# A change to a kernel

A Trainium2 kernel in raw Bass. Each change is traced through the code before it is run; then its result is given, and at the end why.

## The inputs

From the reference program:

~~~python
D_MODEL = 1024
BATCH = 1
SEQ = 512
DEPTH = 1
CHUNK = 64
N_META = 16
Q_BLOCK = 128
EPS = 1e-6
NEG_INF = -1e30
ROPE_BASE = 10000.0
FOX_HEADS = 8
FOX_HEAD_DIM = D_MODEL // (2 * FOX_HEADS)
FOX_WIDTH = FOX_HEADS * FOX_HEAD_DIM
MLA_HEADS = 8
MLA_NOPE_DIM = 64
MLA_ROPE_DIM = 32
MLA_V_DIM = D_MODEL // (2 * MLA_HEADS)
MLA_Q_RANK = D_MODEL // 4
MLA_KV_RANK = D_MODEL // 8
MLA_QK_DIM = MLA_NOPE_DIM + MLA_ROPE_DIM
MLA_WIDTH = MLA_HEADS * MLA_V_DIM
D_MIX = FOX_WIDTH + MLA_WIDTH
IN_SPLITS = (FOX_WIDTH, FOX_WIDTH, FOX_WIDTH, FOX_HEADS, FOX_WIDTH,
             MLA_Q_RANK, MLA_KV_RANK, MLA_ROPE_DIM, MLA_WIDTH)
D_IN = sum(IN_SPLITS)
CTX_LEN = 256
GRID_W = 64
D_MIX_2 = D_MODEL
HEAD_DIM = 64
ATT_HEADS = 8
ATT_KV_HEADS = 2
GQA_GROUP = ATT_HEADS // ATT_KV_HEADS
D_ATT = ATT_HEADS * HEAD_DIM
D_ATT_KV = ATT_KV_HEADS * HEAD_DIM
ATT_SCALE = HEAD_DIM ** -0.5
ROPE_THETA = 10000.0
ROPE_PAIRS = HEAD_DIM // 4
RWKV_HEADS = 8
RWKV_HEAD = 64
D_DECAY_LORA = 64
def setup_inputs(seed=0):
    out = dict(first_inputs(seed))
    for name, value in second_inputs(seed + 1).items():
        if name != "x":
            out[name + "_2"] = value
    return out
def setup_inputs(seed=0):
    import zlib
    import numpy as np
    out = dict(_drawn_inputs(seed))
    spreads = {}
    factors = {'q_norm': 4.3,
     'kv_norm': 2.828,
     'ctx_2': 4.161,
     'c_ctx_2': 3.316,
     'b_ada_2': 7.604,
     'q_gain_2': 8.0,
     'k_gain_2': 8.0,
     'decay_up_2': 8.0,
     'iclr_a0_2': 5.594,
     'iclr_up_2': 3.306,
     'k_k_2': 3.521,
     'k_a_2': 3.224,
     'lnx_g_2': 8.0,
     'lnx_b_2': 54.134,
     'ln1_b_2': 2.947,
     'ln2_b_2': 2.918}
    for name, (base, spread) in spreads.items():
        noise = np.random.default_rng([zlib.crc32(name.encode()), seed]).standard_normal(out[name].shape)
        drawn = base * np.exp(spread * noise) if base else spread * noise
        out[name] = __import__('jax').numpy.asarray(drawn.astype(out[name].dtype))
    for name, factor in factors.items():
        out[name] = (out[name] * factor).astype(out[name].dtype)
    return out
~~~

## The kernel

This version passes the check below. Parts that the changes do not touch are left out, as marked.

~~~python
from contextlib import ExitStack
import concourse.bass as bass
from concourse import mybir
F32 = mybir.dt.float32
ALU = mybir.AluOpType
ACT = mybir.ActivationFunctionType
AX = mybir.AxisListType.X
P = 128
D = 1024
KT = D // P
SEQ, META, CTX = 512, 16, 256
QT = SEQ // P
# ... lines 13 to 21 left out
EPS1, LN_EPS, GN_EPS, L2_EPS = 1e-6, 1e-5, 64e-5, 1e-12
# ... lines 23 to 41 left out
VEC = {}
_at = 0
for _name, _w in (("norm_pre", 8), ("q_norm", 2), ("kv_norm", 1), ("b_f", 1), ("cvec", 16), ("b_ada", 48),
                  ("mu", 14), ("w0", 8), ("a0", 8), ("k_k", 4), ("k_a", 4), ("r_k", 4), ("lnx_g", 4), ("lnx_b", 4)):
# ... lines 46 to 61 stand in the diff
    ("cqT", 2 * 528, PROJ1, MLAPREP), ("ckvT", 528, PROJ1, MLAPREP), ("krT", 528, PROJ1, MLAPREP),
    ("qrow", 4 * 768, MLAPREP, MLAPREP), ("rtmp", 2 * 512, MLAPREP, MLAPREP), ("krow", 5 * 32, PROJ1, PROJ1), ("ktmp", 256, PROJ1, PROJ1),
# ... lines 64 to 70 stand in the diff
    ("gqT", 8 * 512, QTURN, GQA), ("gkT", TOK2, QTURN, GQA),
    ("raw", 2 * 772, PROJ2, QTURN), ("nbr", 2 * 770, PROJ2, QTURN),
    ("rT", 4 * SEQ, PROJ2, RWPOST), ("kT", 4 * TOK2, PROJ2, RWPOST), ("vT", 4 * TOK2, PROJ2, RWPOST),
    ("wal", TOK2, PROJ2, RWKV), ("gl", TOK2, PROJ2, RWPOST),
    ("mixT2", 4 * 512, GQA, ROUTE),
    ("kkT", 4 * TOK2, PROJ2, RWKV), ("kksq", 4 * TOK2, PROJ2, PROJ2), ("kkn", TOK2, PROJ2, QTURN),
    ("lora", 2 * 512, GQA, RWKV), ("gateup", 512, GQA, RWPOST), ("scanc", NSCANC, GQA, RWKV),
    ("yacc", 4 * 512, RWKV, RWPOST), ("scan", N_SCAN * 512, RWKV, RWPOST), ("rwT", 4 * 512, RWPOST, ROUTE),
# ... lines 79 to 150 left out
def unit_list(w):
# ... lines 152 to 168 left out
            units += [rows(w["exp_w_gate_2"][0, e], n), rows(w["exp_w_up_2"][0, e], n)]
        else:
            units += [rows(w["exp_w_down_2"][0, e], n) for n in range(2)]
# ... lines 172 to 183 stand in the diff
    "pe_stage": (
        "gt1_rep gt2_rep aff_turned rank_turned ").split(),
}
def slot_of(n):
    return n % 4 if n < FIRST2 else (n - FIRST2) % 4
def emptied(n):
    return JOBS[n][3], sum(j[3] == JOBS[n][3] for j in JOBS[:n + 1])
def program(nc, w, out):
    at, top = place()
    with ExitStack() as ctx:
        arena = ctx.enter_context(nc.sbuf_tensor("arena", [P, top], F32))
# ... lines 195 to 198 left out
        def sem(name):
            if name not in sems:
                sems[name] = ctx.enter_context(nc.semaphore(name))
            return sems[name]
        def stage(name):
            return sem(next(k for k, v in STAGES.items() if name in v))
        def after(name):
            return stage(name), next(v.index(name) + 1 for v in STAGES.values() if name in v)
        def T(name, lo=0, n=None, p=(0, P)):
            off, size = at[name]
            assert lo + (size - lo if n is None else n) <= size, name
            return arena[p[0]:p[1], off + lo:off + (size if n is None else lo + n)]
# ... lines 211 to 223 left out
        def bank(b, lo=0, n=BANK, p=(0, P)):
            return PS[p[0]:p[1], b * BANK + lo:b * BANK + lo + n]
        def bc(ap, n):
            return ap.unsqueeze(2).broadcast_to([ap.shape[0], ap.shape[1], n])
# ... lines 228 to 241 left out
        st_sum, st_nmean, st_ss, st_var, st_std, st_rstd, st_nb = (small(6) for _ in range(7))
# ... lines 243 to 254 left out
        def phase_end(e):
            e.drain()
            e.sem_inc(sem("phase_left"), 1)
            phase_n[e] = phase_n.get(e, 0) + 1
            e.wait_ge(sem("phase_left"), 4 * phase_n[e])
        def chain(e, name):
            n = [0]
            def link(ins):
                n[0] += 1
                ins.then_inc(sem(name), 1)
                e.wait_ge(sem(name), n[0])
                return ins
# ... lines 267 to 275 left out
        def last_read(i):
            if i < U_UP:
                name, j = PROJ1_UNITS[i]
                last = (name, j) if name == "ada" else ("cmeta", 0) if name == "cqkv" else ("fmeta", 0) if name == "fv" else (name, 3)
                return sem("job_done"), [n for n, a in enumerate(JOBS) if a[1:3] == last][0] + 1
# ... lines 281 to 287 left out
            return sem("job_done"), [n for n, j in enumerate(JOBS) if j[1:3] == LAST_OF_UNIT[i]][0] + 1
        @block.sync
        def _(sp):
            sp.dma_start(C("ident"), w["consts"][:, 0:P]).then_inc(sem("ident_loaded"), 16)
# ... lines 292 to 300 stand in the diff
                    sp.wait_ge(*last_read(i - RING))
                if i == UNIT_OF["cqkv"]:
                    sp.dma_start(unit(i)[:, :, 416:424], w["w_in"][0][:, 1536:1544].rearrange("(k p) n -> p k n", p=P))\
                        .then_inc(sem("flog_loaded"), 16)
                sp.dma_start(unit(i)[:, :, 0:416] if i == UNIT_OF["cqkv"] else unit(i), src).then_inc(loaded(i)[0], 16)
            for x, (src, _, _) in enumerate(units[U_EXP:]):
                slot = XSLOTS[x % XN]
                if x >= XN:
                    sp.wait_ge(*last_read(U_EXP + x - XN))
# ... lines 310 to 316 stand in the diff
            for i, (src, n) in enumerate(srcs):
                if mean:
                    act.wait_ge(sem("nmean_ready"), NMEANS[tag] + i + 1)
                link(act.activation(T(junk, 0, D, (0, n)), src, ACT.Square,
                                    bias=st_nmean[0:n, i:i + 1] if mean else 0.0,
                                    accum_out=st_ss[0:n, i:i + 1]))
            act.sem_inc(stage(f"{tag}_ss"), 1)
            k = len(srcs)
            act.wait_ge(*after(f"{tag}_var"))
            act.activation(st_std[:, 0:k], st_var[:, 0:k], ACT.Sqrt).then_inc(stage(f"{tag}_std"), 1)
        def tile_stats(dve, link, src, i, name):
# ... lines 328 to 330 left out
            dve.tensor_scalar(ln_var[:, i:i + 1], bn_both[:, 1:2], LN_EPS, None, ALU.add)\
                .then_inc(stage(f"{name}_var"), 1)
            dve.wait_ge(*after(f"{name}_std"))
# ... lines 334 to 336 left out
        def tile_root(act, i, name):
            act.wait_ge(*after(f"{name}_var"))
            act.activation(ln_std[:, i:i + 1], ln_var[:, i:i + 1], ACT.Sqrt).then_inc(stage(f"{name}_std"), 1)
# ... lines 340 to 343 left out
        def stats_dve(dve, link, tag, k, mean, eps):
            dve.wait_ge(*after(f"{tag}_ss"))
            dve.tensor_scalar(st_var[:, 0:k], st_ss[:, 0:k], 1.0 / D, eps, ALU.mult, ALU.add)\
                .then_inc(stage(f"{tag}_var"), 1)
            dve.wait_ge(*after(f"{tag}_std"))
            link(dve.reciprocal(st_rstd[:, 0:k], st_std[:, 0:k]))
            if mean:
                dve.wait_ge(sem("nmean_ready"), NMEANS[tag] + k)
                link(dve.tensor_tensor(st_nb[:, 0:k], st_nmean[:, 0:k], st_rstd[:, 0:k], ALU.mult))
# ... lines 353 to 510 left out
        xT = T("xT").rearrange("p (k t) -> p k t", t=528)
        hT = T("hT").rearrange("p (k t) -> p k t", t=TOK2)
        cqT = T("cqT").rearrange("p (k t) -> p k t", t=528)
        cqkv = T("cqkv").rearrange("p (t n) -> p t n", n=424)
        csil = T("csil").rearrange("p (k v) -> p k v", v=32)
        def job_matmuls(pe, name, i, s):
# ... lines 517 to 536 left out
            elif name in ("cq", "ckv"):
                pe.wait_ge(*after("cq_scaled"))
# ... lines 539 to 547 left out
            elif name == "flog":
                pe.wait_ge(sem("slot_dve"), emptied([n for n, j in enumerate(JOBS) if j[1] == "fmeta"][0])[1])
                for t in range(4):
                    pe.transpose(bank(A, t * P, P, (0, 8)), cqkv[:, t, 416:424], ident)
                mm = pe.transpose(bank(B, 0, META, (0, 8)), cqkv[0:META, 4, 416:424], ident[0:META, 0:META])
            elif name in ("fv", "fgate", "cqkv", "mgate"):
                u = unit(UNIT_OF[name])
                n = u.shape[2]
                if name == "cqkv":
                    pe.wait_ge(sem("flog_loaded"), 16)
                first = META if name in ("fgate", "mgate") else 0
                for k in range(KT):
# ... lines 560 to 565 stand in the diff
                        mm = pe.matmul(bank(A, 0, 512, (32 * gp, 32 * gp + 32)), csil[:, 2 * gp + k, :],
                                       u[:, 2 * gp + k, :], start=(k == 0), stop=(k == 1))
            elif name == "adac":
                pe.wait_ge(sem("ada_rows"), i + 1)
                row = T("adarow", i % 2 * 512, 512)
# ... lines 571 to 620 left out
        def jobs_pe(pe, phase, before=None):
            for n, (ph, name, i, _) in enumerate(JOBS):
                if ph != phase:
                    continue
                if (name, i) in FIRST_OF_UNIT:
                    unit_wait(pe, FIRST_OF_UNIT[(name, i)])
                if n >= 4:
                    e, c = emptied(n - 4)
                    pe.wait_ge(sem("slot_dve" if e == "d" else "slot_act"), c)
                if before:
                    before(name, i)
                job_matmuls(pe, name, i, slot_of(n)).then_inc(sem("job_done"), 1)
# ... lines 633 to 722 left out
        def jobs_empty(e, which, phase, after=None):
# ... lines 724 to 736 left out
        ident = C("ident")
        xin = T("xin").rearrange("p (t d) -> p t d", d=D)
        mixT = T("mixT").rearrange("p (k t) -> p k t", t=SEQ)
        xres = T("xres").rearrange("p (t d) -> p t d", d=D)
        ytmp = T("ytmp").rearrange("p (t d) -> p t d", d=D)
        mod = T("mod").rearrange("p (c v) -> p c v", v=2)
        ctxr = T("ctx").rearrange("p (t d) -> p t d", d=D)
        lnx = T("lnx").rearrange("p (t d) -> p t d", d=D)
# ... lines 745 to 761 left out
        SCAN = ("sg", "a", "P", "Ei", "Ev", "Ee", "kd", "alrt0", None, "alrt1", None, "bt", "S", "vN", "R1", "U",
                "AbT", "ArbT", "X", "XT", "Z", "AakT", "ArkT", "bkN", None, "L")
        assert len(SCAN) == N_SCAN
        W = {n: T("scan", i * 512, 512) for i, n in enumerate(SCAN) if n}
        alrt = [T("scan", SCAN.index(f"alrt{b}") * 512, 1024).rearrange("p (a s n) -> p a s n", a=2, n=64)
                for b in range(2)]
        bkN = T("scan", SCAN.index("bkN") * 512, 1024).rearrange("p (a d m) -> p d a m", d=2, a=2)
# ... lines 769 to 771 left out
        def pair(b, half=0):
            return PS[:, 2 * b * BANK:(2 * b + 2) * BANK].rearrange("p (d n) -> p d n", d=2)[:, :, half * 256:
                                                                                            half * 256 + 256]
# ... lines 775 to 780 left out
        def both(name):
            return W[name].rearrange("p (d m) -> p d m", d=2)
# ... lines 783 to 794 left out
        def affine_norm(dve, link, tag, gb, ready=None):
# ... lines 796 to 810 left out
        def rwkv_pe(pe):
# ... lines 812 to 851 left out
            def turned(b, half, src, opens=True):
                for d in range(2):
                    for j2 in range(2):
                        lo = pcol(b, d, half) + j2 * P
                        mm = pe.matmul(PS[:, lo:lo + P], src(d, j2), ident, is_transpose=True, start=(opens and j2 == 0), stop=True,
                                       skip_group_check=True)
                return mm
# ... lines 859 to 864 left out
            def pairs_of(x):
                return lambda d, j2: x[:, d * 256 + j2 * P:d * 256 + j2 * P + P]
# ... lines 867 to 876 left out
            def lora_products(g):
                for d in range(2):
                    tok = step_tok(g, d)
                    for j in range(4):
                        c = (4 * d + j) * 64
                        pe.matmul(bank(6, c, 64), lora[0:64, d, j * P:j * P + P], wal[0:64, tok:tok + 64],
                                  start=True, stop=True)
                        mm = pe.matmul(bank(7, c, 64), lora[64:128, d, j * P:j * P + P], wal[64:128, tok:tok + 64],
                                       start=True, stop=True)
                mm.then_inc(sem("lora_done"), 1)
            lora_products(0)
            def row_op(a):
                return whole(T("scan", SCAN.index("bkN") * 512 + a * 512, 512), B)
            for g in range(12):
                lat = g >= 4
                pe.wait_ge(sem("rt_ready"), g + 1)
                pe.wait_ge(sem("eb_ready"), g + 1)
                two_products(0, "bt", g).then_inc(sem("ab_done"), 1)
                turned(2, 1, values_of(g))
                product(2, 0, A, B, al_of(g), whole(W["bt"], A)).then_inc(sem("an_done"), 1)
# ... lines 897 to 941 stand in the diff
                product(1, 0, A, B, whole(W["L"], A), whole(W["XT"], A)).then_inc(sem("z_done"), 1)
                pe.wait_ge(sem("r1_ready"), g + 1)
                product(0, 1, A, B, whole(W["XT"], A), split(W["R1"], A), clear="bank").then_inc(sem("u_done"), 1)
                if lat:
# ... lines 946 to 948 left out
                product(0, 1, B, B, split(W["X"], B), split(W["U"], B), clear="no").then_inc(sem("u_done"), 1)
                pe.wait_ge(sem("u_ready"), 4 * g + 2)
                product(1, 0, B, B, split(W["X"], B), split(W["U"], B)).then_inc(sem("u_done"), 1)
                pe.wait_ge(sem("u_ready"), 4 * g + 3)
                product(0, 1, B, B, split(W["X"], B), split(W["Z"], B), clear="no").then_inc(sem("u_done"), 1)
# ... lines 954 to 963 left out
            for j in range(4):
# ... lines 965 to 970 left out
                pe.wait_ge(*after("yn_ready"))
# ... lines 972 to 980 left out
            mm.then_inc(stage("gt1_rep"), 1)
# ... lines 982 to 1081 left out
        def rwkv_dve(dve, link):
# ... lines 1083 to 1091 left out
                ins.then_inc(sem("z_in"), 1)
# ... lines 1093 to 1096 left out
                dve.tensor_tensor_scan(W["P"][:, 0:256], C("seg", 0, 256), W["sg"][:, 0:256], 0.0, ALU.mult, ALU.add)
            def other_sums(g):
                dve.tensor_tensor_scan(W["P"][:, 256:512][:, ::-1], C("seg", 256, 256)[:, ::-1],
                                       W["sg"][:, 256:512][:, ::-1], 0.0, ALU.mult, ALU.add)\
# ... lines 1101 to 1121 left out
            for g in range(12):
                lat = g >= 4
                dve.wait_ge(sem("an_done"), g + 1)
                dve.tensor_tensor(W["X"].rearrange("p (s q n) -> p q s n", q=2, n=64), pair4(2), masks("pair0"), ALU.mult).then_inc(sem("x0_masked"), 1)
# ... lines 1126 to 1144 left out
                dve.tensor_tensor(both4("X"), pair4(1), masks("farT"), ALU.mult).then_inc(sem("z_ready"), 1)
# ... lines 1146 to 1148 left out
                dve.tensor_tensor(both("S"), both("S"), pair(1, 1), ALU.add).then_inc(sem("s_summed"), 1)
# ... lines 1150 to 1152 left out
                dve.tensor_tensor(st, st, bc(wcs[g % 2], 64), ALU.mult).then_inc(sem("s_ready"), 1)
# ... lines 1154 to 1164 left out
                dve.scalar_tensor_tensor(out=rk_prod(j), in0=rT[:, j, :], scalar=T("vec", VEC["r_k"][0] + j, 1),
                                         in1=kT[:, j, CTX:TOK2], op0=ALU.mult, op1=ALU.mult)\
# ... lines 1167 to 1174 left out
            dve.tensor_scalar(yvar, yvar, 1.0 / 64, GN_EPS, ALU.mult, ALU.add).then_inc(stage("yvar_ready"), 1)
            dve.wait_ge(*after("ystd_ready"))
            link(dve.reciprocal(yst, ystd))
            dve.tensor_tensor(y3, y3, bc(yst, 64), ALU.mult).then_inc(stage("yn_ready"), 1)
# ... lines 1179 to 1183 left out
                dve.wait_ge(sem("yn_affine"), j + 1)
                link(dve.tensor_tensor(rwT[:, j, :], rwT[:, j, :], W["U"], ALU.add))
                dve.tensor_tensor(rwT[:, j, :], rwT[:, j, :], bank(A + 2), ALU.mult).then_inc(sem("rw_out"), 1)
# ... lines 1187 to 1204 stand in the diff
            jobs_pe(pe, MLAPREP)
            n0 = [n for n, j in enumerate(JOBS) if j[0] == MLAPREP]
            for n in n0[-4:]:
                e, c = emptied(n)
                pe.wait_ge(sem("slot_dve" if e == "d" else "slot_act"), c)
            pe.wait_ge(sem("q_roped"), 4)
            for h in range(H):
                for t in range(4):
                    mm = pe.transpose(bank(h, t * P, P, (0, QK)), qrow[:, t, h * QK:h * QK + QK], ident)
# ... lines 1214 to 1245 left out
            for n in range(len(JOBS) - 4, len(JOBS)):
                pe.wait_ge(sem("slot_act"), emptied(n)[1])
# ... lines 1248 to 1317 left out
            mm.then_inc(stage("gt2_rep"), 1)
# ... lines 1319 to 1321 left out
            pe.wait_ge(*after("aff_ready"))
            for t in range(4):
                mm = pe.transpose(bank(4, t * P, P, (0, EXP)), aff[:, t, :], ident)
            mm.then_inc(stage("aff_turned"), 1)
            pe.wait_ge(*after("rank_ready"))
            for t in range(4):
                mm = pe.transpose(bank(5, t * EXP, EXP), T("ln1", 0, 2048, (0, EXP))[:, 512 + t * P:512 + t * P + P],
                                  ident[0:EXP, 0:EXP])
            mm.then_inc(stage("rank_turned"), 1)
            phase_end(pe)
            experts_pe(pe)
            phase_end(pe)
        @block.scalar
# ... lines 1335 to 1360 stand in the diff
                        n = META if t == 4 else P
                        for lo, w, c in ((0, 256, t), (256, 128, 5 + t)):
                            ins = link(act.activation(T("junk", 0, w, (0, n)), cqkv[0:n, t, lo:lo + w], ACT.Square,
                                                      accum_out=mss[0:n, c:c + 1]))
                    act.sem_inc(stage("mss_ready"), 1)
                if (name, i) == ("fv", 3):
                    act.wait_ge(*after("mvar_ready"))
                    act.activation(mstd, mss, ACT.Sqrt).then_inc(stage("mstd_ready"), 1)
                if (name, i) != ("fgate", 1):
                    return
                act.wait_ge(*after("flog_ready"))
# ... lines 1372 to 1375 left out
                act.activation(lz, lz, ACT.Ln, bias=1.0).then_inc(stage("logf_ready"), 1)
# ... lines 1377 to 1381 left out
            act.wait_ge(sem("slot_act"), sum(j[3] == "a" for j in JOBS if j[0] <= MLAPREP))
# ... lines 1383 to 1390 left out
            def hT_half(i):
                act.wait_ge(sem("h_turned"), i + 1)
                v, A = (1, 6 - 2 * i) if i < 2 else (0, 2 * i - 4)
                for k in range(4):
                    ins = act.activation(hT[:, k, i * P:i * P + P], bank(A, k * P, P), ACT.Identity,
                                         scale=omsc[:, 8 * v + k:8 * v + k + 1], bias=mod[:, k, v:v + 1])
# ... lines 1397 to 1399 left out
            for t in range(4):
                act.wait_ge(sem("y_done"), t + 1)
                act.activation(T("junk"), PS[:, t * 1024:t * 1024 + 1024], ACT.Square, accum_out=st_ss[:, t:t + 1])\
                    .then_inc(stage(f"ys{t}_ss"), 1)
                act.wait_ge(*after(f"ys{t}_var"))
                act.activation(st_std[:, t:t + 1], st_var[:, t:t + 1], ACT.Sqrt).then_inc(stage(f"ys{t}_std"), 1)
# ... lines 1406 to 1441 left out
            def rates(g):
                act.wait_ge(sem("z_in"), g + 1)
                if g:
                    act.wait_ge(sem("wc_ready"), g)
                act.activation(W["sg"], W["sg"], ACT.Tanh, scale=0.5).then_inc(sem("sg_tanh"), 1)
                act.activation(W["a"], W["a"], ACT.Tanh, scale=0.5).then_inc(sem("a_tanh"), 1)
            def key_factors(g):
                act.wait_ge(sem("a_tanh"), g + 1)
                for j in range(4):
                    ins = act.activation(both4("kd")[:, :, j, :], both4("a")[:, :, j, :], ACT.Identity,
                                         scale=kah[:, j:j + 1], bias=kao[:, j:j + 1])
                ins.then_inc(sem("kf_ready"), 1)
            def decays(g):
                act.wait_ge(sem("p_ready"), g + 1)
                act.activation(W["Ev"], W["P"], ACT.Exp, scale=DECAY).then_inc(sem("ev_ready"), 1)
                act.activation(W["Ei"], W["P"], ACT.Exp, scale=-DECAY).then_inc(sem("ei_ready"), 1)
            def decays_before(g):
                act.wait_ge(sem("ex_ready"), g + 1)
                act.activation(W["Ee"], W["Ee"], ACT.Exp, scale=-DECAY).then_inc(sem("e_ready"), 1)
# ... lines 1461 to 1465 left out
            for g in range(12):
                act.wait_ge(sem("ab_done"), g + 1)
                act.activation(W["AbT"].rearrange("p (s q n) -> p q s n", q=2, n=64), pair_wide(0, 0), ACT.Copy)\
                    .then_inc(sem("at_ready"), 1)
                if g >= 4:
# ... lines 1471 to 1491 stand in the diff
                        key_factors(g + 1)
                act.wait_ge(sem("r1_done"), g + 1)
                act.activation(both("R1"), pair(3, 0), ACT.Copy).then_inc(sem("r1_ready"), 1)
                for n in range(4):
                    act.wait_ge(sem("u_done"), 4 * g + n + 1)
                    act.activation(both("Z" if n == 2 else "U"), pair(1, 0) if n == 2 else pair(0, 1), ACT.Copy)\
# ... lines 1498 to 1502 left out
            act.wait_ge(*after("yvar_ready"))
            act.activation(ystd, yvar, ACT.Sqrt).then_inc(stage("ystd_ready"), 1)
            for j in range(4):
                act.wait_ge(sem("rw_cols"), j + 1)
                act.activation(rwT[:, j, :], bank(3 * (j % 2)), ACT.Identity, scale=T("vec", VEC["lnx_g"][0] + j, 1),
                               bias=T("vec", VEC["lnx_b"][0] + j, 1)).then_inc(sem("yn_affine"), 1)
            phase_end(act)
            act.dma_start(T("x2"), x1_dram).then_inc(sem("x1_back"), 16)
            act.dma_start(T("ln1"), w["ln1"].broadcast_to([P, 2 * D])).then_inc(sem("ln1_loaded"), 16)
            act.dma_start(T("router"), w["router_w_2"][0].rearrange("(p k) e -> p k e", k=KT))\
                .then_inc(sem("router_loaded"), 16)
            act.wait_ge(*after("gt1_rep"))
            act.activation(T("grow"), PS[:, 6 * BANK:8 * BANK], ACT.Copy).then_inc(stage("gt1_ready"), 1)
            def h2T_half(t):
# ... lines 1517 to 1519 left out
                for k in range(4):
                    ins = act.activation(h2T[:, t % 2, k, :], bank(2 * t, k * P, P), ACT.Identity,
                                         scale=omsc[:, 16 + k:17 + k], bias=mod[:, 24 + k, 0:1])
# ... lines 1523 to 1529 left out
            act.wait_ge(*after("logits_in"))
            act.activation(T("aff"), T("aff"), ACT.Exp).then_inc(stage("aff_exp"), 1)
            act.wait_ge(*after("gt2_rep"))
            act.activation(T("grow2"), PS[:, 2 * BANK:4 * BANK], ACT.Copy).then_inc(stage("gt2_ready"), 1)
            phase_end(act)
            def xin_half(p):
                act.wait_ge(sem("gathered"), 2 * p + 1)
                for k in range(4):
                    ins = act.activation(xinT[:, p % 2, k, :], bank(4, k * P, P), ACT.Identity,
                                         scale=omsc[:, 16 + k:17 + k], bias=mod[:, 24 + k, 0:1])
                ins.then_inc(sem("xin_act"), 1)
            def hot_left(p):
# ... lines 1542 to 1544 left out
                act.activation(hotT[:, p % 2, :], bank(4), ACT.Copy).then_inc(sem("hotT_ready"), 1)
# ... lines 1546 to 1565 left out
            act.dma_start(T("ln2"), w["ln2"].broadcast_to([P, 2 * D])).then_inc(sem("ln2_loaded"), 16)
            stats_act(act, link, "o", [(x2[:, t, :], P) for t in range(4)], True, "junk2")
# ... lines 1568 to 1570 left out
            act.wait_ge(sem("out_stored"), 64)
        @block.vector
        def _(dve):
# ... lines 1574 to 1593 stand in the diff
            qsin = C("qsin").rearrange("p (t n) -> p t n", n=16)
            krow = T("krow").rearrange("p (t n) -> p t n", n=32)
            tmp_rope = [T("ktmp")]
            def rope(x1, x2, c, s, o1, o2, shape):
# ... lines 1598 to 1609 left out
                dve.tensor_tensor(t[1], x2, s, ALU.mult)
                dve.tensor_tensor(t[2], x1, s, ALU.mult)
                link(dve.tensor_tensor(t[3], x2, c, ALU.mult))
# ... lines 1613 to 1618 stand in the diff
                    dve.tensor_scalar(mss[:, 5:10], mss[:, 5:10], 1.0 / 128, EPS1, ALU.mult, ALU.add)\
                        .then_inc(stage("mvar_ready"), 1)
                    dve.wait_ge(sem("const_loaded"), 16)
                    for lo, hi, n in ((0, 4, P), (4, 5, META)):
                        kr = cqkv[0:n, lo:hi, 384:416]
# ... lines 1624 to 1626 left out
                if name == "flog":
                    dve.wait_ge(sem("slot_dve"), emptied([n for n, j in enumerate(JOBS) if j[1] == "flog"][0])[1])
                    dve.tensor_scalar(z, z, T("vec", VEC["b_f"][0], 1, (0, 8)), None, ALU.add)\
                        .then_inc(stage("flog_ready"), 1)
                    dve.wait_ge(*after("mstd_ready"))
# ... lines 1632 to 1637 left out
                    ins.then_inc(stage("cq_scaled"), 1)
                if (name, i) != ("fq", 0):
                    return
                dve.wait_ge(*after("logf_ready"))
# ... lines 1642 to 1660 left out
            def rope_q(name, i):
                dve.wait_ge(sem("slot_dve"), emptied([n for n, j in enumerate(JOBS) if j[1:3] == (name, i)][0])[1])
# ... lines 1663 to 1780 left out
                    link(dve.tensor_scalar(kkT[:, j, :], kT[:, j, :], T("vec", VEC["k_k"][0] + j, 1), None, ALU.mult))
# ... lines 1782 to 1921 left out
            for t in range(4):
                row_mean(dve, link, "o", t, x2[:, t, :])
# ... lines 1924 to 1930 stand in the diff
            pool.memset(T("fkT", 0, 8 * 528, (64, 128)), 0.0)
            pool.memset(T("fqT", 0, 8 * 512, (64, 128)), 0.0).then_inc(sem("fox_padded"), 1)
# ... lines 1933 to 1945 left out
            pool.dma_start(mqT[QK:QK + 4, :, :], rep(w["chunk_rows"][:, 0:SEQ], 8)).then_inc(sem("side_rows"), 16)
# ... lines 1947 to 1953 left out
            pool.dma_start(T("norm_post"), w["norm_post"].broadcast_to([P, D])).then_inc(sem("npost_loaded"), 16)
# ... lines 1955 to 1979 left out
            pool.wait_ge(sem("lora_loaded"), 48)
            pool.wait_ge(sem("gate_loaded"), 16)
            phase_end(pool)
# ... lines 1983 to 1988 stand in the diff
                    pool.wait_ge(sem("kk_ready"), 4)
                for d in range(2):
                    tok = step_tok(g, d)
                    ins = pool.tensor_tensor(by("bt", d), by("bt", d), kkT[:, :, tok:tok + 64], ALU.mult)
                ins.then_inc(sem("pool_chain"), 1)
                pool.wait_ge(sem("kf_ready"), g + 1)
                for d in range(2):
                    tok = step_tok(g, d)
                    ins = pool.tensor_tensor(by("kd", d), by("kd", d), kT[:, :, tok:tok + 64], ALU.mult)
                ins.then_inc(sem("pool_chain"), 1)
                pool.wait_ge(sem("ev_ready"), g + 1)
                pool.wait_ge(sem("pool_chain"), 3 * g + 3)
                pool.tensor_tensor(W["bt"], W["bt"], W["Ev"], ALU.mult)
                pool.tensor_tensor(W["kd"], W["kd"], W["Ev"], ALU.mult).then_inc(sem("eb_ready"), 1)
# ... lines 2003 to 2008 left out
            pool.memset(W["S"], 0.0).then_inc(sem("state_clear"), 1)
            factors(0)
            for g in range(12):
                if g >= 4:
                    pool.wait_ge(sem("rb_ready"), g - 3)
# ... lines 2014 to 2047 left out
        before = (s < o) if d == 0 else (s > o)
# ... lines 2049 to 2052 left out
        for lv in range(1, 4):
# ... lines 2054 to 2076 left out
def vectors(a):
# ... lines 2078 to 2089 left out
    ada = cols(a["b_ada_2"][0], 48).copy()
# ... lines 2091 to 2119 left out
~~~

## The check

Each version is built for the chip and then run in the instruction-level simulator with its race detector on. The run must end, and the outputs must be finite and agree with the reference within bounds. A version can fail by a data race, a semaphore race, a deadlock, NaN or inf, wrong values, a read of memory that it has not written, or a refusal by the build. The simulator fills memory that was never written with NaN and refuses most reads of bytes that still belong to an earlier tile.

## Change 1, to the kernel above

~~~diff
--- before.py
+++ after.py
@@ -46,16 +46,16 @@
     VEC[_name] = (_at, _w)
     _at += _w
 NVEC = _at
-(LOAD, PROJ1, FOX, MLAPREP, MLA, OUT1, MOD, PROJ2, QTURN, GQA, RWKV, RWPOST, OUT2, ROUTE, EXPERTS,
- FINAL) = range(16)
+(LOAD, FIRST, PROJ1, FOX, MLAPREP, MLA, OUT1, MOD, PROJ2, QTURN, GQA, RWKV, RWPOST, OUT2, ROUTE, EXPERTS,
+ FINAL) = range(17)
 N_SCAN = 26
 LIVES = [
     ("const", NCONST, LOAD, FINAL), ("vec", NVEC, LOAD, FINAL), ("small", 608, LOAD, FINAL),
-    ("xin", 5 * D, LOAD, LOAD), ("junk", D, LOAD, MOD), ("junk2", D, FINAL, FINAL),
+    ("xin", 5 * D, LOAD, FIRST), ("junk", D, LOAD, MOD), ("junk2", D, FINAL, FINAL),
     ("xT", KT * 528, LOAD, PROJ1),
     ("fqT", 8 * SEQ, PROJ1, FOX), ("fkT", 8 * 528, PROJ1, FOX), ("fv", 5 * 512, PROJ1, FOX),
     ("cum", 528, PROJ1, FOX), ("fox_cum", 528, PROJ1, PROJ1), ("fgate", 4 * 512, PROJ1, FOX), ("mgate", 4 * 512, PROJ1, MLA),
-    ("cqkv", 5 * 424, PROJ1, PROJ1), ("mixT", 8 * SEQ, FOX, MOD),
+    ("cqkv", 5 * 424, LOAD, PROJ1), ("mixT", 8 * SEQ, FOX, MOD),
     ("prob", 4 * 640, PROJ1, FOX), ("probT", 4 * 640, FOX, FOX), ("mprob", 4 * 640, MLAPREP, MLA),
     ("mprobT", 4 * 640, MLA, MLA), ("gprob", 4 * 768, GQA, GQA), ("gprobT", 4 * 768, GQA, GQA), ("scaled", 256, FOX, MLA), ("factor", 256, FOX, GQA),
     ("qrot", 3 * 512, PROJ2, QTURN),
@@ -64,7 +64,7 @@
     ("mqT", 8 * 512, MLAPREP, MLA), ("mkT", 8 * 528, MLAPREP, MLA), ("mv", 5 * 512, MLAPREP, MLA),
     ("xres", 4 * D, MLA, MOD), ("norm_post", D, MLA, MOD),
     ("ytmp", 2 * D, OUT1, MOD),
-    ("mod", 96, PROJ1, FINAL), ("csil", 256, LOAD, PROJ1), ("adarow", 2 * 512, PROJ1, PROJ1), ("ctx", 2 * D, MLA, MOD), ("lnx", 6 * D, OUT1, MOD),
+    ("mod", 96, LOAD, FINAL), ("csil", 256, LOAD, PROJ1), ("adarow", 2 * 512, LOAD, PROJ1), ("ctx", 2 * D, MLA, MOD), ("lnx", 6 * D, OUT1, MOD),
     ("hT", KT * TOK2, OUT1, PROJ2),
     ("gq", 4 * 512, OUT1, QTURN), ("gkv", 6 * 256, OUT1, GQA), ("gsq", 512, PROJ2, QTURN),
     ("gtmp", 2 * 256, PROJ2, QTURN), ("gains", 128, PROJ2, QTURN),
@@ -172,12 +172,12 @@
     return units
 STAGES = {
     "dve_stage": (
-        "small_clear csil_clear xs_var mvar_ready flog_ready cq_scaled hs0_var hs1_var ys0_var hs2_var ys1_var hs3_var "
+        "small_clear csil_clear x4_var x0_var x1_var x2_var x3_var mvar_ready flog_ready cq_scaled hs0_var hs1_var ys0_var hs2_var ys1_var hs3_var "
         "ys2_var hs4_var ys3_var hs5_var gvar_ready kkn_ready "
         "yvar_ready yn_ready z0_var f0_var z1_var f1_var z2_var f2_var z3_var f3_var logits_in aff_ready rank_ready  "
         "o_var ").split(),
     "act_stage": (
-        "xs_ss xs_std mss_ready mstd_ready logf_ready hs0_std hs1_std ys0_ss ys0_std hs2_std ys1_ss ys1_std "
+        "x4_ss x4_std x0_ss x0_std x1_ss x1_std x2_ss x2_std x3_ss x3_std mss_ready mstd_ready logf_ready hs0_std hs1_std ys0_ss ys0_std hs2_std ys1_ss ys1_std "
         "hs3_std ys2_ss ys2_std hs4_std ys3_ss ys3_std hs5_std gstd_ready "
         "ystd_ready gt1_ready z0_std f0_std z1_std f1_std z2_std f2_std z3_std f3_std aff_exp gt2_ready  "
         "o_ss o_std ").split(),
@@ -292,9 +292,11 @@
             sp.dma_start(T("vec"), w["vecs"]).then_inc(sem("vec_loaded"), 16)
             xin = T("xin").rearrange("p (t d) -> p t d", d=D)
             sp.dma_start(xin[0:META, 4, :], w["meta"]).then_inc(sem("x_loaded4"), 16)
-            for t in range(4):
-                sp.dma_start(xin[:, t, :], w["x"][0, t * P:(t + 1) * P, :]).then_inc(sem(f"x_loaded{t}"), 16)
+            sp.dma_start(xin[:, 0, :], w["x"][0, 0:P, :]).then_inc(sem("x_loaded0"), 16)
             for i, (src, k, n) in enumerate(units[:U_EXP]):
+                if i == 1:
+                    for t in range(1, 4):
+                        sp.dma_start(xin[:, t, :], w["x"][0, t * P:(t + 1) * P, :]).then_inc(sem(f"x_loaded{t}"), 16)
                 if i == RING:
                     sp.dma_start(T("const", P), w["consts"][:, P:NCONST]).then_inc(sem("const_loaded"), 16)
                 if i >= RING:
@@ -310,7 +312,7 @@
                 elif slot < RING:
                     sp.wait_ge(*last_read(max(i for i in range(U_EXP) if i % RING == slot)))
                 else:
-                    sp.wait_ge(sem("phase_left"), 4 * 8)
+                    sp.wait_ge(sem("phase_left"), 4 * 7)
                 sp.dma_start(unit(U_EXP + x), src).then_inc(loaded(U_EXP + x)[0], 16)
         NMEANS = {"o": 0}
         def stats_act(act, link, tag, srcs, mean, junk):
@@ -560,6 +562,7 @@
                     mm = pe.matmul(bank(A, 0, n, (0, rows)), xT[:, k, first + i * P:first + i * P + rows], u[:, k, :],
                                    start=(k == 0), stop=(k == KT - 1))
             elif name == "ada":
+                pe.wait_ge(sem("csil_ready"), 1)
                 u = unit(FIRST_OF_UNIT[(name, i)])
                 for k in range(2):
                     for gp in range(4):
@@ -897,45 +900,44 @@
                 pe.wait_ge(sem("z_in"), g + 1)
                 if g > 4:
                     pe.wait_ge(sem("y_added"), 2 * (g - 4))
-                turned(3, 0, pairs_of(W["bt"]))
-                turned(3, 1, pairs_of(W["kd"])).then_inc(sem("rows_done"), 1)
+                if g < 11:
+                    lora_products(g + 1)
                 if g:
                     pe.wait_ge(sem("s_summed"), g)
                 two_products(1, "kd", g).then_inc(sem("ak_done"), 1)
+                pe.wait_ge(sem("at_ready"), g + 1)
+                pe.wait_ge(sem("vn_ready"), g + 1)
                 pe.wait_ge(sem("x0_ready"), g + 1)
-                pe.wait_ge(sem("vn_ready"), g + 1)
-                turned(2, 0, pairs_of(W["X"])).then_inc(sem("xt_done"), 1)
-                pe.wait_ge(sem("at_ready"), g + 1)
+                turned(2, 1, pairs_of(W["AbT"]))
+                turned(2, 0, pairs_of(W["X"]), opens=False).then_inc(sem("xt_done"), 1)
+                if lat:
+                    pe.wait_ge(sem("rb_ready"), g - 3)
                 for lv in range(1, 4):
                     if lv > 1:
                         pe.wait_ge(sem("x_ready"), 2 * g + lv - 1)
                     product(0, 0, B, A, whole(W["AbT"], B), (whole if lv == 1 else split)(W["X"], B))\
                         .then_inc(sem("z_done"), 1)
                     if lv == 1:
-                        if g < 11:
-                            pe.wait_ge(sem("rows_ready"), 2 * g + 2)
-                            lora_products(g + 1)
                         pe.wait_ge(sem("ak_ready"), g + 1)
                         opened(1, 0, W["X"])
                     if lv == 2:
                         if g < 11:
                             pe.wait_ge(sem("z_in"), g + 2)
-                        else:
-                            pe.wait_ge(sem("rows_ready"), 2 * g + 2)
+                        turned(3, 0, pairs_of(W["bt"]))
+                        turned(3, 1, pairs_of(W["kd"])).then_inc(sem("rows_done"), 1)
+                    if lv == 3:
+                        pe.wait_ge(sem("rows_ready"), 2 * g + 2)
                         product(3, 0, B, A, split(W["AakT"], B), whole(W["vN"], B), clear="bank")\
                             .then_inc(sem("r1_begun"), 1)
-                    if lv == 3:
                         pe.wait_ge(sem("r1_begun"), g + 1)
                         if g:
                             pe.wait_ge(sem("s_ready"), g)
                         product(3, 0, A, A, al_of(g), split(W["S"], A), clear="no").then_inc(sem("r1_done"), 1)
                     pe.wait_ge(sem("z_ready"), 4 * g + lv)
-                    pe.wait_ge(sem("xt_ready"), 5 * g + (1, 2, 4)[lv - 1])
+                    pe.wait_ge(sem("xt_ready"), 5 * g + lv + 1)
                     if lv < 3:
                         product(1, 0, A, B, whole(W["XT"], A), split(W["Z"], A), clear="no")\
                             .then_inc(sem("x_done"), 1)
-                    if lv == 2:
-                        turned(2, 1, pairs_of(W["AbT"]), opens=False)
                     product(2, 0, A, A, split(W["Z"], A), whole(W["XT"], A), clear="no", by_direction=True)\
                         .then_inc(sem("xt_done"), 1)
                 pe.wait_ge(sem("xt_ready"), 5 * g + 5)
@@ -1187,18 +1189,28 @@
         @block.tensor
         def _(pe):
             pe.wait_ge(sem("ident_loaded"), 16)
-            for t in range(5):
-                pe.wait_ge(sem("x_scaled"), t + 1)
+            def turn_x(t, A):
+                pe.wait_ge(sem("x_scaled"), t + 2)
+                for k in range(KT):
+                    mm = pe.transpose(bank(A + k // 4, k % 4 * P, P), xin[:, t, k * P:k * P + P], ident)
+                mm.then_inc(sem("x_turned"), 1)
+            pe.wait_ge(sem("x_scaled"), 1)
             for k in range(KT):
-                if k >= 4:
-                    pe.wait_ge(sem("xT_dve" if k % 2 == 0 else "xT_act"), (k - 4) // 2 + 1)
-                A = 2 * (k % 4)
-                for t in range(4):
-                    pe.transpose(bank(A, t * P, P), xin[:, t, k * P:k * P + P], ident)
-                pe.transpose(bank(A + 1, 0, META), xin[0:META, 4, k * P:k * P + P], ident[0:META, 0:META])\
-                    .then_inc(sem("x_turned"), 1)
-            phase_end(pe)
-            jobs_pe(pe, PROJ1)
+                mm = pe.transpose(bank(2, k * META, META), xin[0:META, 4, k * P:k * P + P], ident[0:META, 0:META])
+            mm.then_inc(sem("x_turned"), 1)
+            turn_x(0, 4)
+            def tiles_in(name, i):
+                if (name, i) == ("cqkv", 1):
+                    turn_x(1, 6)
+                if (name, i) == ("ada", 0):
+                    turn_x(2, 6)
+                if (name, i) == ("cqkv", 2):
+                    pe.wait_ge(sem("slot_dve"), emptied(0)[1])
+                    turn_x(3, 0)
+                if name == "cqkv":
+                    pe.wait_ge(sem("xT_act"), i + 1)
+                    pe.wait_ge(sem("xT_dve"), i + 2)
+            jobs_pe(pe, PROJ1, tiles_in)
             phase_end(pe)
             att_pe(pe, "fox")
             phase_end(pe)
@@ -1335,26 +1347,32 @@
         def _(act):
             link = chain(act, "act_chain")
             act.wait_ge(*after("small_clear"))
-            for i, t in enumerate((4, 0, 1, 2, 3)):
+            act.activation(st_std[:, 5:6], st_var[:, 5:6], ACT.Sqrt)
+            def xT_half(t, A):
+                act.wait_ge(sem("x_turned"), t + 2)
+                for k in range(4):
+                    ins = act.activation(xT[:, k, META + t * P:META + t * P + P], bank(A, k * P, P), ACT.Copy,
+                                         scale=T("vec", VEC["norm_pre"][0] + k, 1))
+                ins.then_inc(sem("xT_act"), 1)
+            for t in (4, 0, 1, 2, 3):
                 n = META if t == 4 else P
                 act.wait_ge(sem(f"x_loaded{t}"), 16)
-                link(act.activation(T("junk", 0, D, (0, n)), xin[0:n, t, :], ACT.Square, accum_out=st_ss[0:n, t:t + 1]))
-            act.sem_inc(stage("xs_ss"), 1)
-            act.wait_ge(*after("xs_var"))
-            act.activation(st_std[:, 0:5], st_var[:, 0:5], ACT.Sqrt).then_inc(stage("xs_std"), 1)
-            act.wait_ge(sem("vec_loaded"), 16)
-            g = T("vec", VEC["norm_pre"][0], 8)
-            for k in range(1, KT, 2):
-                act.wait_ge(sem("x_turned"), k + 1)
-                A = 2 * (k % 4)
-                act.activation(xT[:, k, META:528], bank(A), ACT.Copy, scale=g[:, k:k + 1])
-                act.activation(xT[:, k, 0:META], bank(A + 1, 0, META), ACT.Copy, scale=g[:, k:k + 1])\
-                    .then_inc(sem("xT_act"), 1)
+                act.activation(T("junk", 0, D, (0, n)), xin[0:n, t, :], ACT.Square, accum_out=st_ss[0:n, t:t + 1])\
+                    .then_inc(stage(f"x{t}_ss"), 1)
+                act.wait_ge(*after(f"x{t}_var"))
+                act.activation(st_std[0:n, t:t + 1], st_var[0:n, t:t + 1], ACT.Sqrt).then_inc(stage(f"x{t}_std"), 1)
+                if t == 4:
+                    act.wait_ge(sem("vec_loaded"), 16)
+                if t == 0:
+                    xT_half(0, 4)
             act.wait_ge(*after("csil_clear"))
             act.activation(csil[:, :, 0:2], T("vec", VEC["cvec"][0], 16).rearrange("p (k v) -> p k v", v=2), ACT.Silu)\
                 .then_inc(sem("csil_ready"), 1)
-            phase_end(act)
+            xT_half(1, 6)
+            xT_half(2, 6)
             def log_of_forget(name, i):
+                if (name, i) == ("ada", 0):
+                    xT_half(3, 0)
                 if (name, i) == ("fv", 1):
                     act.wait_ge(sem("slot_dve"), emptied([n for n, j in enumerate(JOBS) if j[1] == "cmeta"][0])[1])
                     for t in range(5):
@@ -1471,21 +1489,20 @@
                     act.activation(both4("ArbT"), pair_wide(0, 1), ACT.Copy).then_inc(sem("rb_ready"), 1)
                 act.wait_ge(sem("x0_masked"), g + 1)
                 act.activation(both("vN"), pair(2, 1), ACT.Copy).then_inc(sem("vn_ready"), 1)
-                act.wait_ge(sem("rows_done"), g + 1)
-                for d in range(2):
-                    act.activation(bkN[:, d], bank(6 + d).rearrange("p (a m) -> p a m", a=2), ACT.Copy)\
-                        .then_inc(sem("rows_ready"), 1)
-                    if d == 0:
-                        act.wait_ge(sem("xt_done"), 4 * g + 1)
-                        act.activation(both("XT"), pair(2, 0), ACT.Copy).then_inc(sem("xt_ready"), 1)
+                act.wait_ge(sem("xt_done"), 4 * g + 1)
+                act.activation(both("XT"), pair(2, 0), ACT.Copy).then_inc(sem("xt_ready"), 1)
+                act.activation(both("L"), pair(2, 1), ACT.Copy).then_inc(sem("xt_ready"), 1)
                 for lv in range(1, 4):
                     if lv < 3:
                         act.wait_ge(sem("x_done"), 2 * g + lv)
                         act.activation(both("X"), pair(1, 0), ACT.Copy).then_inc(sem("x_ready"), 1)
+                    if lv == 2:
+                        act.wait_ge(sem("rows_done"), g + 1)
+                        for d in range(2):
+                            act.activation(bkN[:, d], bank(6 + d).rearrange("p (a m) -> p a m", a=2), ACT.Copy)\
+                                .then_inc(sem("rows_ready"), 1)
                     act.wait_ge(sem("xt_done"), 4 * g + lv + 1)
                     act.activation(both("XT"), pair(2, 0), ACT.Copy).then_inc(sem("xt_ready"), 1)
-                    if lv == 2:
-                        act.activation(both("L"), pair(2, 1), ACT.Copy).then_inc(sem("xt_ready"), 1)
                     if lv == 1 and g < 11:
                         rates(g + 1)
                     if lv == 2 and g < 11:
@@ -1574,20 +1591,32 @@
             link = chain(dve, "dve_chain")
             dve.memset(T("small"), 1.0).then_inc(stage("small_clear"), 1)
             dve.memset(T("csil"), 0.0).then_inc(stage("csil_clear"), 1)
-            stats_dve(dve, link, "xs", 5, False, EPS1)
-            for t in range(5):
+            def scaled_x(t):
                 n = META if t == 4 else P
-                dve.tensor_scalar(xin[0:n, t, :], xin[0:n, t, :], st_rstd[0:n, t:t + 1], None, ALU.mult)\
+                c = slice(t, t + 1)
+                dve.wait_ge(*after(f"x{t}_ss"))
+                dve.tensor_scalar(st_var[0:n, c], st_ss[0:n, c], 1.0 / D, EPS1, ALU.mult, ALU.add)\
+                    .then_inc(stage(f"x{t}_var"), 1)
+                dve.wait_ge(*after(f"x{t}_std"))
+                link(dve.reciprocal(st_rstd[0:n, c], st_std[0:n, c]))
+                dve.tensor_scalar(xin[0:n, t, :], xin[0:n, t, :], st_rstd[0:n, c], None, ALU.mult)\
                     .then_inc(sem("x_scaled"), 1)
+            def xT_half(t, A):
+                dve.wait_ge(sem("x_turned"), t + 2)
+                for k in range(4, KT):
+                    ins = dve.tensor_scalar(xT[:, k, META + t * P:META + t * P + P], bank(A + 1, (k - 4) * P, P),
+                                            T("vec", VEC["norm_pre"][0] + k, 1), None, ALU.mult)
+                ins.then_inc(sem("xT_dve"), 1)
+            scaled_x(4)
+            scaled_x(0)
             dve.wait_ge(sem("vec_loaded"), 16)
-            g = T("vec", VEC["norm_pre"][0], 8)
-            for k in range(0, KT, 2):
-                dve.wait_ge(sem("x_turned"), k + 1)
-                A = 2 * (k % 4)
-                dve.tensor_scalar(xT[:, k, META:528], bank(A), g[:, k:k + 1], None, ALU.mult)
-                dve.tensor_scalar(xT[:, k, 0:META], bank(A + 1, 0, META), g[:, k:k + 1], None, ALU.mult)\
-                    .then_inc(sem("xT_dve"), 1)
-            phase_end(dve)
+            dve.wait_ge(sem("x_turned"), 1)
+            dve.tensor_tensor(xT[:, :, 0:META], bank(2, 0, P).rearrange("p (k t) -> p k t", t=META),
+                              bc(T("vec", VEC["norm_pre"][0], 8), META), ALU.mult).then_inc(sem("xT_dve"), 1)
+            xT_half(0, 4)
+            for t in range(1, 4):
+                scaled_x(t)
+            xT_half(1, 6)
             mcos = C("mcos").rearrange("p (t n) -> p t n", n=16)
             msin = C("msin").rearrange("p (t n) -> p t n", n=16)
             qcos = C("qcos").rearrange("p (t n) -> p t n", n=16)
@@ -1613,6 +1642,8 @@
                 dve.tensor_tensor(o1, t[0], t[1], ALU.subtract)
                 return dve.tensor_tensor(o2, t[2], t[3], ALU.add)
             def forget_sums(name, i):
+                if name == "cqkv" and i < 2:
+                    xT_half(2 + i, 6 if i == 0 else 0)
                 if (name, i) == ("fv", 2):
                     dve.wait_ge(*after("mss_ready"))
                     dve.tensor_scalar(mss[:, 0:5], mss[:, 0:5], 1.0 / 256, EPS1, ALU.mult, ALU.add)
@@ -1924,7 +1955,8 @@
             affine_norm(dve, link, "o", "ln2", "out_ready")
         @block.gpsimd
         def _(pool):
-            phase_end(pool)
+            pool.wait_ge(sem("xT_act"), 4)
+            pool.wait_ge(sem("xT_dve"), 5)
             pool.memset(fv[:, 4, :], 0.0).then_inc(sem("rows_cleared"), 1)
             pool.memset(T("prob"), 0.0).then_inc(sem("rows_cleared"), 1)
             pool.wait_ge(sem("rows_cleared"), 2)
@@ -1983,6 +2015,8 @@
             ka = T("vec", VEC["k_a"][0], 4)
             def factors(g):
                 pool.wait_ge(sem("a_tanh"), g + 1)
+                if g:
+                    pool.wait_ge(sem("rows_done"), g)
                 pool.tensor_scalar(W["bt"], W["a"], 0.5, 0.5, ALU.mult, ALU.add).then_inc(sem("pool_chain"), 1)
                 pool.wait_ge(sem("pool_chain"), 3 * g + 1)
                 if g == 0:
~~~

### Trace

1. The hunks, in order.
 - Constants: a new phase FIRST. `xin` lives LOAD..FIRST; `cqkv`, `mod` and `adarow` now start at LOAD.
 - STAGES: `xs_*` is replaced by x4, x0, x1, x2, x3 entries.
 - sync: x tiles 1..3 are loaded after unit 0; the `phase_left` wait goes from 32 to 28.
 - `ada` job: a wait on `csil_ready`.
 - rwkv_pe: the row turns (banks 6, 7) move to lv 2, `lora_products` moves to the front, the AbT turn moves before lv 1.
 - tensor: `turn_x` into banks 4/5, 6/7, 6/7, 0/1, meta into bank 2; the first `phase_end` is gone.
 - scalar, vector and gpsimd: matching halves; `factors` waits on `rows_done`.

2. Phase count. Each of the four engines (PE, ACT, DVE, Pool) loses one `phase_end`: `phase_end(pe)`, `phase_end(act)`, `phase_end(dve)` and `phase_end(pool)` are all in the removed lines. `phase_left` rises by four per phase, so 4*8 becoming 4*7 names the same moment. The count closes.

3. Lives. With no barrier between LOAD and PROJ1, any PROJ1 buffer could lie over `xin`. `xin` lives LOAD..FIRST (0..1) and PROJ1 is 2, so `place` may put `fqT`, `fkT`, `fv`, `prob`, `cum`, `fgate`, `mgate`, `krow`, `cqT` or `ckvT` on `xin`. Those first written by Pool (`fv[:, 4]`, `prob`, `fkT`, `fqT` pads) sit behind `xT_act` 4 and `xT_dve` 5, which means that every tile has been turned and copied. Those written by job emptying come next.

4. Which jobs run before the last turn? `("cqkv", 2)` triggers `turn_x(3, 0)`. The hook reads `("cqkv",1)`, `("ada",0)`, `("cqkv",2)` in turn, so cqkv 0 and 1 and some ada jobs come earlier, and `emptied(0)` frees banks 0/1. Their outputs are `cqkv` and `adarow`, two of the three moved to LOAD. Jobs after cqkv 2 are issued after turn 3 on PE, and PE matmuls complete in program order, so `job_done` for them follows the read of `xin` by turn 3. An emptier writing a PROJ1 buffer waits for that job. That ordering closes the overlay.

5. Does anything else write a PROJ1 buffer early? DMA by Pool follows the same waits. The sync ring units start in LOAD in both versions. The DVE `scaled_x` writes precede `x_turned`. `flog_loaded` targets a unit. The ACT early copies fill `xT` and `csil`. Closed.

6. Bank use at the start. slot_of(n) = n % 4, and job matmuls use `A`; the passing code's slots hold two banks each, `bank(A)` and `bank(B)`. Slot 0 is banks 0/1, slot 1 is 2/3, slot 2 is 4/5, slot 3 is 6/7, as `turn_x(3,0)` after `emptied(0)` implies.
 - Meta in bank 2 collides with job 1 (slot 1) unless DVE has read it.
 - Tile 0 in 4/5 collides with job 2; tiles 1 and 2 in 6/7 collide with job 3.

7. The order of JOBS is left out. The hooks show cqkv 0 first, then cqkv 1, ada 0, cqkv 2, perhaps cqkv 3. `before` runs after the slot wait.
 - cqkv 0 is n=0: waits `xT_act` 1 and `xT_dve` 2. DVE increments: meta 1, tile 0 gives 2. So bank 2 and 4/5 are read by then (tile 0 also by ACT). Banks 2, 4, 5 are clear before job 0.
 - cqkv 1 is n=1 on bank 2/3: first `turn_x(1,6)`, then `xT_act` 2, `xT_dve` 3. Tile 1 in 6/7 is read before job 1.
 - ada 0, n=2: `turn_x(2,6)` writes 6/7, already drained by step 7's waits. The job itself has 4/5. No wait on tile 2 there.
 - cqkv 2, n=3 on slot 3 (6/7): `emptied(0)` wait, turn 3 into 0/1, then waits `xT_act` 3 and `xT_dve` 4, so tile 2 has left 6/7.
 - n=4 takes slot 0, banks 0/1, where tile 3 sits. If it is cqkv 3, it waits `xT_act` 4, `xT_dve` 5. If it is another job such as ada 1, nothing printed guards banks 0/1 beyond `emptied(0)`.

8. Could n=4 be ada 1? ACT runs `xT_half(3, 0)` in `log_of_forget("ada", 0)`, an `after` hook, and DVE runs its half after cqkv 1. If job 4 were ada, its matmul would overwrite tile 3 unread. The phrase `("cqkv", 2)` at n=3 with ada interleaved every third job would be cqkv 0, cqkv 1, ada 0, cqkv 2, cqkv 3. `unit_wait` and JOBS construction are unseen; the printed lines do not contradict a fitting order. `emptied(0)` through `slot_dve` fits cqkv 0 emptied by DVE.

9. Deadlock at the start? ACT: tile loop 4, 0, `xT_half(0)`, 1, 2, 3, then `csil_ready`, `xT_half(1)`, `xT_half(2)`, then jobs. `xT_half(2)` needs `x_turned` 4, which PE issues at ada 0, after cqkv 1's matmuls were issued; these need `xT_act` 2 and `xT_dve` 3. DVE: scaled 4, 0, meta, tile 0, scaled 1..3, `xT_half(1)`, then cqkv 0 emptied, `xT_half(2, 6)`. PE reaches `turn_x(1)` at `x_scaled` 3 and cqkv 0 before it. Turn 3 needs `emptied(0)`, a DVE act needing job 0 and, ahead of it on DVE, `turn_x(1, 6)`, which PE issues earlier. DVE's tile 3 half comes after emptying cqkv 1. ACT's hook at ada 0 waits `x_turned` 5, issued before job 3. If ACT empties ada 0, all proceed: no cycle.

10. `x_turned`: meta 1, tile t gives t+2; both readers wait t+2. `x_scaled`: order 4, 0, 1, 2, 3, and `turn_x(t)` waits t+2. These agree.

11. ACT's `st_std[:, 5:6]` from `st_var[:, 5:6]`: both lie in `small`, memset to 1.0 and waited on. `st_std` is written without a link; column 5 has no later accessor. `junk` is written by successive Squares; the wait on `x{t}_var` between them follows `x{t}_ss`, which rides on the Square itself. Closed. Stage order in `dve_stage` x4, x0, x1, x2, x3 matches emission, and act's ss/std pairs match too.

12. DMA order: with unit 0 between tile 0 and tiles 1..3, each has its own semaphore. `i == 1` always occurs.

13. RWKV. bkN now takes bank 6/7 copies at lv 2. `lora_products(g+1)` writes banks 6, 7 at the loop front for g, after `z_in` g+1, which says DVE read the old ones. Row turns then overwrite 6/7 at lv 2 after `z_in` g+2: read. The next `lora_products(g+2)` comes in iteration g+1 after PE's `rows_ready` 2g+2. For g=11, nothing was issued to 6/7 since z_in 12. Closed.

14. W["bt"] and W["kd"] are read later, at lv 2 of g; `rates(g+1)` at ACT runs after lv 1's `xt_ready`, writing `sg` and `a`. `factors(g+1)` waits `rows_done` g+1 before writing bt: closed. W["kd"] is rewritten by ACT's `key_factors(g+1)`, placed under `lv == 2`, after `rows_done` g+1 was waited in the same lv 2 on ACT. Closed. `rates` needs `z_in` g+2 from DVE, which needs `lora_done` g+2, now issued early.

15. bank 2 half 1: `vn` is read by ACT, and `vn_ready` is waited before `turned(2,1, AbT)`. DVE's `x0_masked` precedes. `turned(2, 0, X, opens=False)` writes fresh columns after a start flag in the same banks: the transposes themselves overwrite, as the Trainium skill's PSUM page says transposes without the flag overwrite where bits are clear. fp32 transposes set bits on their own columns only; the AbT transpose with `start` cleared the bank's bits, so half 0 overwrites, and the later by_direction `clear="no"` accumulates on XT in half 0. Previously half 0 opened and half 1 did not, so the roles are mirrored.

16. But `turned` has `start=(opens and j2 == 0)` for both d, each in its own bank: half 1 clears each bank. Sound. L: ACT reads bank 2 half 1 right after XT, before `xt_ready` 5g+2; PE's level 1 product into bank 2 waits 5g+lv+1 = 5g+2. `xt_ready` counts: XT, L, lv1, lv2, lv3 = 5; lv 2 waits 5g+3, lv 3 5g+4, end 5g+5. Agreement. ACT writes L of g while PE still reads L of g-1? The product with L precedes `xt_done` of g on PE. Closed.

17. ACT now waits `x_done` 2g+2 and then `rows_done`: PE at lv 2 issues rows before `x_done` of lv 2. PE's lv 3 waits `rows_ready`; ACT emits it before waiting `xt_done` of lv 2, already issued. Bank 6/7 bkN writes against g-1 readers: the last bkN products precede the row turns on PE. `r1_begun` writes pair 3's group after `ak_done`; bank 6/7 versus `product(3,0)`: pair b=3 spans banks 6/7, the row banks, hence the `rows_ready` wait. R1 leaves bank 6/7 via `r1_done`; next front `lora_products(g+1)` into 6/7 needs R1 read: `r1_ready` is waited by PE in iteration g. Closed.

18. Early `rb_ready` wait on PE: ACT issues it after `at_ready`, before `x0_masked`; no cycle. The wait puts ACT's read of bank 0 through `pair_wide(0, 1)` ahead of the `lv` products. Closed.

19. Weighing: the riskiest new access is tile 3 in banks 0/1 against job 4, closed by `pe.wait_ge(sem("xT_act"), i + 1)` if job 4 is cqkv 3. No printed line yields a failure, so a pass is forecast, with a bank or overlay race as the residue.

Verdict before the run: it passes the check (chance of passing: 73 in 100).

### Result

The version passed the check. It also gave the right result on a Trainium2 chip.

## Why change 1 passed

A near version failed with a data race:

~~~text
RaceCondition: Single-core race (core 0)
WRITE(arena) without proper synchronization with prior op READ(arena) which is PE instruction #2259, but this WRITE is only synchronized with PE instructions through #2242.
Prior Instruction I-3341 :  PE Matmult wait:S[z_in]>=2 out=[dt.float32@PS_set+3072:[[4096, 128], [1, 128]]] in=[dt.float32@arena_set:[[36760, 128], [1, 128]], dt.float32@arena_set+25728:[[36760, 128], [1, 128]]] start_tensor_calc=True stop_tensor_calc=True is_transpose=True tile_size=(128, 128) tile_position=(0, 0) 
[cut]
~~~

From that version to this one:

~~~diff
--- before.py
+++ after.py
@@ -2016,4 +2016,6 @@
             def factors(g):
                 pool.wait_ge(sem("a_tanh"), g + 1)
+                if g:
+                    pool.wait_ge(sem("rows_done"), g)
                 pool.tensor_scalar(W["bt"], W["a"], 0.5, 0.5, ALU.mult, ALU.add).then_inc(sem("pool_chain"), 1)
                 pool.wait_ge(sem("pool_chain"), 3 * g + 1)
~~~

The easiest place to break is `W["bt"]` in the scan. Change 1 moves `turned(3, 0, pairs_of(W["bt"]))` from the front of PE's iteration to level 2. In the passing kernel ACT ran `act.wait_ge(sem("rows_done"), g + 1)` before level 1, so `rates(g + 1)`, and the `a_tanh` on which Pool starts `factors(g + 1)`, followed the turn. That wait now stands at level 2, after `rates(g + 1)`.

The new `pool.wait_ge(sem("rows_done"), g)` restores the order: `factors(g)` overwrites `W["bt"]` only after the row turns of iteration g-1. PE needs nothing from those `factors` to reach them.

The near version lacks only these two lines. Its message names a PE transpose waiting on `z_in>=2` and writing PSUM column 3072, which is bank 6: the first `bt` turn of g=0. The write is ordered through PE #2242, short of the read #2259. The writer's name is cut; it is likely `pool.tensor_scalar(W["bt"], ...)` of `factors(1)`.

The deciding rule, that an overwrite must wait for the completion of the earlier engine's read, comes from the message and from the skill's overview of independent engines. `W["kd"]` is held by ACT's own `rows_done` wait before `key_factors(g + 1)`.

The trace in hindsight. The forecast was right. Step 14 decided it: it names `rows_done` g+1 before `factors(g+1)` writes `bt`, the wait whose lack raced in the near version. Step 19 ranks tile 3 as riskiest instead.

Step 17, "next front `lora_products(g+1)`", is off: after iteration g the next front issues `lora_products(g+2)`; its ordering argument stands. Steps 15 and 16 say "bank 2" for `pair(2, ...)`, which is banks 4 and 5; step 18's "bank 0" is likewise pair 0, banks 0 and 1. Step 13's "nothing was issued to 6/7 since z_in 12" holds only from the wait at the front of iteration 11: iteration 10 turns its rows and forms R1 in banks 6 and 7 after its own wait on `z_in` 12, and PE's waits on `rows_ready` and `r1_ready` cover those.

Steps 6 to 9 rest on the left-out JOBS order and bank assignment, and steps 13, 16 and 17 partly on left-out scan lines. The simulator pass settles the doubt about job 4 against banks 0/1 and about overlays on `xin` for the checker; the chip run gave the right result.

To carry over. When a reader of a buffer is moved later in a loop, find the wait through which the next overwrite was ordered behind it, and check whether the overwriting engine still inherits that order or now waits on the read's own semaphore.
